# A change to a kernel

A Trainium2 kernel in raw Bass. Each change is traced through the code before it is run; then its result is given, and at the end why.

## The inputs

From the reference program:

~~~python
D_MODEL = 1024
BATCH = 1
SEQ = 128
DEPTH = 1
DEC_BATCH = 1
DEC_SEQ = 128
PAST_LEN = 128
GRID_W = 64
POOL_WIDTH = 512
POOL_GROUPS = 4
POOL_GROUP_DIM = POOL_WIDTH // POOL_GROUPS
POOL_WINDOWS = (2, 4, 8, 16)
RWKV_WIDTH = 512
RWKV_HEAD_SIZE = 64
RWKV_HEADS = RWKV_WIDTH // RWKV_HEAD_SIZE
DECAY_LORA = 64
AAA_LORA = 64
GATE_LORA = 128
N_EXPERTS = 32
TOP_K = 4
D_FF = 1024
SWIGLU_ALPHA = 1.702
SWIGLU_LIMIT = 7.0
RMS_EPS = 1e-6
GN_EPS = 1e-5 * RWKV_HEAD_SIZE
N_MOD = 6
OFF_R = POOL_WIDTH
OFF_MERGE = OFF_R + 3 * RWKV_WIDTH + 2 * DECAY_LORA + 2 * AAA_LORA + GATE_LORA
IN_COLS = OFF_MERGE + 2 * D_MODEL
SHIFT_COLS = OFF_MERGE - OFF_R
kernel_name = "pool_birwkv7_moe_prefix_dit"
~~~

The reference program's inputs, by name, type and shape:

~~~text
x_prompt: float32 [1, 128, 1024]
x_sample: float32 [1, 128, 1024]
state_fwd: float32 [1, 1, 8, 64, 64]
state_bwd: float32 [1, 1, 8, 64, 64]
c: float32 [1, 1024]
c_ctx: float32 [1024]
w_mod: float32 [1, 1024, 6144]
b_mod: float32 [1, 6144]
norm_mix_w: float32 [1, 1024]
w_in: float32 [1, 1024, 4480]
b_merge: float32 [1, 2048]
pool_w: float32 [1, 4, 128, 128]
pool_scale: float32 [1, 512]
w_pool_out: float32 [1, 512, 1024]
shift_mu: float32 [1, 1920]
decay_w0: float32 [1, 2, 512]
decay_w2: float32 [1, 2, 64, 512]
iclr_a0: float32 [1, 2, 512]
iclr_a2: float32 [1, 2, 64, 512]
gate_w2: float32 [1, 128, 512]
k_k: float32 [1, 512]
k_a: float32 [1, 512]
r_k: float32 [1, 8, 64]
ln_x_w: float32 [1, 512]
ln_x_b: float32 [1, 512]
w_rwkv_out: float32 [1, 512, 1024]
w_o: float32 [1, 1024, 1024]
norm_ffn_w: float32 [1, 1024]
router_w: float32 [1, 1024, 32]
router_b: float32 [1, 32]
expert_w_gu: float32 [1, 32, 1024, 2048]
expert_b_gu: float32 [1, 32, 2048]
expert_w_down: float32 [1, 32, 1024, 1024]
expert_b_down: float32 [1, 32, 1024]
norm_final_w: float32 [1024]
~~~

## The kernel

This version passes the check below. Parts that the changes do not touch are left out, as marked.

~~~python
import concourse.bass as bass
from concourse import mybir
from contextlib import ExitStack
F32 = mybir.dt.float32
I32 = mybir.dt.int32
U32 = mybir.dt.uint32
ALU = mybir.AluOpType
ACT = mybir.ActivationFunctionType
AX = mybir.AxisListType
P = 128
D = 1024
T = 128
NS = 2
# ... lines 14 to 24 left out
NE = 32
FF = 1024
SLOTS = 64
EXTRA = 16
ITEMS = NE + EXTRA + 1
# ... lines 30 to 45 left out
def front_chunks():
    out, at = [], {}
    def add(kind, i, slot):
# ... lines 49 to 67 left out
    for i in range(8):
        add("A", i, i)
    for n, k in enumerate((("R", 6), ("R", 7), ("B", 0), ("R", 2), ("B", 1), ("B", 2), ("R", 3), ("B", 3), ("B", 4), ("R", 0),
                           ("B", 5), ("B", 6), ("R", 1), ("B", 7), ("B", 8), ("R", 4), ("B", 9), ("B", 10), ("R", 5), ("B", 11),
                           ("B", 12))):
        add(k[0], k[1], n % FRING)
    for i in range(2):
        add("P", i, i)
    for i in range(13, 16):
        add("B", i, i - 8)
    for i, slot in enumerate((2, 3, 4, 5, 6, 7, 6, 7)):
        add("M", i, slot)
    add("PO", 0, 6)
    add("PO", 1, 7)
    add("RO", 0, 10)
    for i, slot in enumerate((0, 1, 4, 5)):
        add("WO", i, slot)
    add("RO", 1, 8)
# ... lines 86 to 96 left out
def trunk_kernel(nc, A, O, scratch):
    ctx = ExitStack()
    sems = {}
    def S(name):
        if name not in sems:
            sems[name] = ctx.enter_context(nc.semaphore(name))
        return sems[name]
# ... lines 104 to 107 left out
    ones = sb("ones", [P, P])
    upp = sb("upp", [P, P])
    mqr = sb("mqr", [P, 2, 2, P])
# ... lines 111 to 119 left out
    eidx = sb("eidx", [P, P])
# ... lines 121 to 141 left out
    stat = sb("stat", [P, 8])
# ... lines 143 to 197 left out
    x2t = bt[:].rearrange("p d s c t -> p (d s c t)").rearrange("p (s c) -> p s c", s=NS)
# ... lines 199 to 201 left out
    scale2 = area[:, 1024:3072].rearrange("p (s c) -> p s c", s=NS)
    shift2 = [area[:, 3072:4096], pr[:, 8:12, :].rearrange("p m t -> p (m t)")]
# ... lines 204 to 226 left out
    top8 = sb("top8", [P, NS, 8])
# ... lines 228 to 234 left out
    rank = sb("rank", [P, NS, NE])
# ... lines 236 to 239 left out
    cnt = sb("cnt", [NE, 8])
    fl = sb("fl", [NE, 3])
    posc = sb("posc", [NE, 3])
    oh16 = sb("oh16", [NE, 3, EXTRA])
    e16 = sb("e16", [NE, 2, EXTRA])
    item = sb("item", [1, ITEMS + 1], I32)
    base = sb("base", [P, ITEMS])
    fstat = sb("fstat", [P, 4])
    banks = [ctx.enter_context(nc.psum_tensor(f"bank{i}", [P, 512], F32)) for i in range(8)]
# ... lines 249 to 261 left out
    AFTER = {n: i + 1 for names in (
        ("prmT", "xnT", "prbT", "pcnt", "gate0", "gate1", "s0", "norm", "inorm", "vt0", "vt1", "rk", "pooled", "mixed"),
        ("grow", "mean", "var", "istd", "shift", "shiftb", "logits", "rank", "pos", "list")) for i, n in enumerate(names)}
    IDENT, MASKS, LISTS = 1, 2, 3
    block = ctx.enter_context(nc.Block())
    @block.sync
    def _(sp):
# ... lines 269 to 348 left out
        def expert(it, e):
            for u in range(NU):
                sp.wait_ge(S("chunk_used"), it * NU + (u + 1 - NU))
                expert_unit(e, u)
        with sp.Fori(1, NE - 1) as it:
            expert(it, it)
        sp.wait_ge(S("items_ready"), 1)
        n_items = sp.value_load(item[0:1, ITEMS:ITEMS + 1], min_val=NE, max_val=NE + EXTRA)
        with sp.Fori(NE - 1, n_items) as it:
            expert(it, sp.value_load(item[0:1, bass.ds(it, 1)], min_val=0, max_val=NE - 1))
        sp.wait_ge(S("stored"), 96)
    @block.gpsimd
    def _(pool):
        g = nc.gpsimd
        n = [0]
        def step(ins):
            n[0] += 1
            ins.then_inc(S("pool_step"), 1)
            pool.wait_ge(S("pool_step"), n[0])
        def signal(ins, name, count):
            ins.then_inc(S(name), 1)
            pool.wait_ge(S(name), count)
        def keep(dst, src, pattern, op, fill, b=0, cm=1):
            step(g.affine_select(out=dst, in_=src, compare_op=op, fill=fill, base=b, pattern=pattern,
                                 channel_multiplier=cm))
        def build_spread():
            step(g.memset(spread[:], 0.0))
            for q in range(NT):
                ins = g.affine_select(out=spread[:].rearrange("p (h c) -> p h c", h=2), in_=spread[:].rearrange("p (h c) -> p h c", h=2),
                                      compare_op=ALU.not_equal, fill=1.0, base=-32 * q, pattern=[[-1, 2], [0, HS]], channel_multiplier=1)
                if q < NT - 1:
                    step(ins)
            signal(ins, "spread_ready", 1)
        step(g.memset(ident[:], 0.0))
        step(g.memset(ones[:], 1.0))
        keep(ident[:], ident[:], [[-1, P]], ALU.not_equal, 1.0)
        step(g.memset(epsr[:], RMS_EPS))
        step(g.memset(epsg[:], GN_EPS))
        step(g.memset(cpad[:], 0.0))
        signal(g.memset(rowlo[:], 0.0), "consts_ready", IDENT)
        keep(upp[:], ones[:], [[1, P]], ALU.is_gt, 0.0, cm=-1)
        keep(mqr[:, 0, 0, :], ones[:], [[1, P]], ALU.is_gt, 0.0, cm=-1)
        keep(mqr[:, 0, 1, :], ones[:], [[1, P]], ALU.is_ge, 0.0, cm=-1)
        keep(mqr[:, 1, 0, :], ones[:], [[-1, P]], ALU.is_gt, 0.0)
        keep(mqr[:, 1, 1, :], ones[:], [[-1, P]], ALU.is_ge, 0.0)
        step(g.memset(rowlo[0:HS, :], 1.0))
        step(g.memset(hsum[:], 0.0))
        for h in range(2):
            r = slice(h * HS, (h + 1) * HS)
            step(g.memset(hsum[r, h:h + 1], 1.0))
        step(g.memset(bones[:], 0.0))
        step(g.memset(bmean[:], 0.0))
        for h in range(2):
            step(g.memset(bones[h * HS:(h + 1) * HS, h * HS:(h + 1) * HS], 1.0))
            step(g.memset(bmean[h * HS:(h + 1) * HS, h * HS:(h + 1) * HS], 1.0 / HS))
# ... lines 404 to 410 stand in the diff
        step(g.iota(iotai[:], [[0, P]], base=0, channel_multiplier=1))
        step(g.tensor_copy(eidx[:], iotai[:]))
        step(g.tensor_copy(iota3[:], iota2[:, 0:3]))
        step(g.iota(item[:, 0:NE], [[1, NE]], base=0, channel_multiplier=0))
        step(g.memset(item[:, NE:ITEMS + 1], 0))
        signal(g.tensor_scalar(thr3[:], iota2[:, 0:3], float(SLOTS), float(SLOTS), ALU.mult, ALU.add), "consts_ready", LISTS)
        pool.wait_ge(S("pu_mm"), 2)
        signal(g.memset(ring[:, 0:2, :], 0.0), "yz_ready", 1)
        def bonus(j):
            src = (bt, kt_)[j]
            for d in range(2):
                g.tensor_tensor(bfin[:, d, :, :], src[:, d, 0, :, :], fin[:, d, :].unsqueeze(2).to_broadcast([P, NT, T]),
                                ALU.mult).then_inc(S("bf_ready"), 1)
        pool.wait_ge(S("front_mm"), AFTER["rk"])
        pool.wait_ge(S("fin_ready"), 1)
        pool.wait_ge(S("scan_ops_ready"), 1)
        bonus(0)
        pool.wait_ge(S("bk_done"), 2)
        bonus(1)
        pool.wait_ge(S("merge_mm"), 8)
        signal(g.memset(ring[:, 4:6, :], 0.0), "yz_ready", 2)
        pool.wait_ge(S("grow_ready"), 1)
        pool.dma_start(scratch.rearrange("g s (k p) -> (g s k) p", p=P), grow).then_inc(S("gates_out"), 16)
        pool.wait_ge(S("gates_out"), 16)
        pool.wait_ge(S("x6_mm"), 2)
        step(g.memset(s0p, 0.0))
        for h in range(2):
            r = slice(h * HS, (h + 1) * HS)
            signal(g.tensor_copy(s0p[r, :, h, :], s0t[r, :, :]), "s0p_ready", h + 1)
        pool.wait_ge(S("y_mm"), 2)
        for s in range(NS):
            pool.dma_start(gbc[:, s, :], scratch[0, s:s + 1, :].to_broadcast([P, D])).then_inc(S("gbc_in"), 16)
        for s in range(NS):
            pool.dma_start(scale2[:, s, :], scratch[2, s:s + 1, :].to_broadcast([P, D])).then_inc(S("mod_in"), 16)
        for s in range(NS):
            pool.dma_start(shift2[s], scratch[3, s:s + 1, :].to_broadcast([P, D])).then_inc(S("mod_in"), 16)
        pool.wait_ge(S("yn_ready"), 1)
        signal(g.memset(zero, 0.0), "zero_ready", 1)
        for r in range(4):
# ... lines 450 to 456 stand in the diff
        pool.dma_start(wbuf, A["norm_final_w"].rearrange("(a n) -> a n", a=1).to_broadcast([P, D])).then_inc(S("wfin_in"), 16)
    @block.tensor
    def _(pe):
        mm = nc.tensor.matmul
        tr = nc.tensor.transpose
        pe.wait_ge(S("consts_ready"), IDENT)
        pe.wait_ge(S("rows_a_in"), 96)
        tr(banks[0][:, 0:96], rows_a[:], ident[0:96, 0:96]).then_inc(S("front_mm"), 1)
        for s in range(NS):
            pe.wait_ge(S("xn_ready"), s + 1)
            for k in range(KT):
                b = banks[1 + k // 2]
                last = tr(b[:, (k % 2) * TT + s * T:(k % 2) * TT + (s + 1) * T], xn[:, s, k * P:(k + 1) * P], ident[:])
        last.then_inc(S("front_mm"), 1)
        def mod_rows(kind, b, out, done):
            r = b % MC
            arrived(pe, AT[kind, b])
            w = ring_in(AT[kind, b])
            for k in range(2):
                for j in range(MG):
                    last = mm(out[32 * j:32 * (j + 1), :], cpad[:, 2 * r + k, :], w[:, k, j * MW:(j + 1) * MW],
                              start=(r + k == 0), stop=(r == MC - 1 and k == 1))
            last.then_inc(S(done), 1)
        def mod_turn(rows, out, done):
            for h in range(2):
                last = tr(out[:, h * P:(h + 1) * P], rows[:, h * P:(h + 1) * P], ident[:])
            last.then_inc(S(done), 1)
        pe.wait_ge(S("cpad_ready"), 1)
        for g in range(2):
            for r in range(MC):
                mod_rows("A", MC * g + r, banks[MODA_BANK[g]][:, 0:TT], "moda_mm")
                if g and r < MC - 1:
                    if r == 0:
                        pe.wait_ge(S("consts_ready"), MASKS)
                    mm(banks[6][:, :], ones[:], mqr[:].rearrange("p d k t -> p (d k t)"), start=True, stop=True)
# ... lines 492 to 515 left out
        pe.wait_ge(S("consts_ready"), MASKS)
        pe.wait_ge(S("mrow_ready"), 2)
        for _ in range(2):
            mm(banks[5][:, :], ones[:], mqr[:].rearrange("p d k t -> p (d k t)"), start=True, stop=True)
        mm(banks[5][:, :], ones[:], pband[:].rearrange("p g t -> p (g t)"), start=True, stop=True).then_inc(S("front_mm"), 1)
# ... lines 521 to 861 left out
        def grow_turn():
            pe.wait_ge(S("gcol_ready"), 1)
            pe.wait_ge(S("bk_ready"), 4)
            tr(banks[6][0:64, 0:P], gcol[:].rearrange("p g s k -> p (g s k)"), ident[:]).then_inc(S("late_mm"), 1)
# ... lines 866 to 900 left out
        last.then_inc(S("late_mm"), 1)
# ... lines 902 to 917 left out
        last.then_inc(S("late_mm"), 1)
# ... lines 919 to 924 left out
        last.then_inc(S("late_mm"), 1)
# ... lines 926 to 930 left out
        last.then_inc(S("late_mm"), 1)
        branch("RO", kk, "rout_mm", range(KT))
        pe.wait_ge(S("shift_ready"), 1)
        mm(banks[7][:, NE:NE + NS * NE], ones[0:NE, :], lg[0:NE, :, :].rearrange("p s e -> p (s e)"), start=True, stop=True).then_inc(S("late_mm"), 1)
        def x1_turn(c):
            for s in range(NS):
                pe.wait_ge(S("wo_used"), 2 * c + s + 1)
                for k in (2 * c, 2 * c + 1):
                    last = tr(banks[XT[2 * (c % 2) + k % 2]][:, s * T:(s + 1) * T], x[:, s, k * P:(k + 1) * P], ident[:])
            last.then_inc(S("x1t_mm"), 1)
        def logits(c):
            pe.wait_ge(S("x1a_ready"), c + 1)
            pe.wait_ge(S("x1d_ready"), c + 1)
            for k in (2 * c, 2 * c + 1):
                for s in range(NS):
                    last = mm(banks[4 + s][:, 0:NE], hnT[:, k, s * T:(s + 1) * T], rws[:, s, k, :], start=(k == 0), stop=(k == KT - 1))
            return last
        def zero_sums(j):
            mm(banks[j][:, :], zero, mqr[:].rearrange("p d k t -> p (d k t)"), start=True, stop=True)
        pe.wait_ge(S("rout_used"), KT)
        for c in range(4):
            arrived(pe, AT["WO", c])
            for s in range(NS):
                n = 2 * c + s
                if n >= 2:
                    pe.wait_ge(S("wo_used"), n - 1)
                for k in range(KT):
# ... lines 958 to 976 stand in the diff
        for s in range(NS):
            last = mm(banks[7][0:NE, 64:65], sel[:, s, :], ones[:, 0:1], start=(s == 0), stop=(s == 1))
        last.then_inc(S("late_mm"), 1)
        def gather():
            for s in range(NS):
                for h in range(2):
                    last = mm(banks[6][h * SLOTS:(h + 1) * SLOTS, :], p2[:, s, 0:SLOTS], x2t[:, s, h * 512:(h + 1) * 512],
                              start=(s == 0), stop=(s == NS - 1))
            last.then_inc(S("gathered"), 1)
        def gather_turn():
            for jj in range(2):
                for i in range(2):
# ... lines 989 to 1016 stand in the diff
                for h in range(2):
# ... lines 1018 to 1030 stand in the diff
            pe.wait_ge(S("pw_ready"), it + 1)
            for s in range(NS):
                last = tr(banks[7][:, s * T:(s + 1) * T], pw[:, s, :], ident[:])
            last.then_inc(S("pwt_done"), 1)
            pe.wait_ge(S("g_ready"), it + 1)
            for h in range(2):
                q = slice(h * NE, (h + 1) * NE)
                last = mm(G[h * SLOTS:(h + 1) * SLOTS, :], sele[q, :], bdn[q, :], start=True, stop=False)
            last.then_inc(S("sele_used"), 1)
            pe.wait_ge(S("act_ready"), it + 1)
            for i in range(4):
                last = tr(L[:, i * P:(i + 1) * P], act_[:, i::4], ident[:])
            last.then_inc(S("actT_done"), 1)
            pe.wait_ge(S("sel_ready"), it + 2)
            gather()
            pe.wait_ge(S("actT_ready"), it + 1)
            for u in range(DN_UNITS):
                j = 2 * (GU_UNITS + u)
                pe.wait_ge(S(f"slot{j}_full"), it * 16 + 16 * (FRONT_USES[j] + 1))
                w = ring[:, j:j + 2, :].rearrange("p g (i n) -> p (g i) n", i=2)
                for i in range(4):
                    for h in range(2):
                        last = mm(G[h * SLOTS:(h + 1) * SLOTS, :], actT[:, i, u, :], w[:, i, h * 512:(h + 1) * 512],
                                  start=False, stop=(u == DN_UNITS - 1 and i == 3))
                last.then_inc(S("chunk_used"), 1)
            pe.wait_ge(S("xgt_ready"), it + 2)
            gather_turn()
            pe.wait_ge(S("pwt_ready"), it + 1)
            pe.wait_ge(S("ysb_ready"), it + 1)
            for s in range(NS):
                for h in range(2):
                    r = slice(h * SLOTS, (h + 1) * SLOTS)
                    last = mm(banks[2 * s + h][:, :], pwt[r, s, :], ysb[r, :], start=False, stop=True, skip_group_check=True)
                last.then_inc(S(("scattered_ctx", "scattered_lat")[s]), 1)
# ... lines 1065 to 1071 stand in the diff
        with pe.Fori(NE - 1, n_items) as it:
            expert(it)
    @block.scalar
    def _(act):
        af = nc.scalar.activation
        act.wait_ge(S("x_in"), 32)
        act.wait_ge(S("consts_ready"), IDENT)
        for s in range(NS):
            af(junk[:, s, :], x[:, s, :], ACT.Square, accum_out=stat[:, s:s + 1]).then_inc(S("sq_done"), 1)
        act.wait_ge(S("sq_done"), 2)
        af(stat[:, 2:4], stat[:, 0:2], ACT.Sqrt, bias=epsr[:], scale=1.0 / D).then_inc(S("rms1_ready"), 1)
        act.wait_ge(S("prm_ready"), 1)
        af(csig[:].rearrange("p s k -> p (s k)"), prm[:, 0:16], ACT.Sigmoid).then_inc(S("csig_ready"), 1)
        for g in range(2):
            act.wait_ge(S("moda_mm"), MC * (g + 1))
            af(mrow_a[:, g, :], banks[MODA_BANK[g]][:, 0:TT], ACT.Copy).then_inc(S("mrow_ready"), 1)
        act.wait_ge(S("front_mm"), AFTER["xnT"])
        act.wait_ge(S("moda_ready"), 1)
        for k in range(4):
            for s in range(NS):
                o = (k % 2) * TT + s * T
                last = af(hnT[:, k, s * T:(s + 1) * T], banks[1 + k // 2][:, o:o + T], ACT.Identity,
                          bias=moda[:, 0, k, s:s + 1], scale=moda[:, 1, k, s:s + 1])
            last.then_inc(S("hna_ready"), 1)
        def raw_out(n):
            act.wait_ge(S("proj_done"), n + 1)
# ... lines 1098 to 1261 left out
        z_out(0, 1)
        u_out(0, 0)
        u_out(0, 1)
        z_out(1, 0)
        z_out(1, 1)
        act.wait_ge(S("state_mm"), 1)
        act.wait_ge(S("leaf_ready"), 2)
        for h in range(2):
            r = slice(h * HS, (h + 1) * HS)
            for dd in range(2):
                last = af(so[r, dd * NT:(dd + 1) * NT, :], banks[2 + dd][r, :].rearrange("p (q k) -> p q k", q=NT)[:, :, r], ACT.Copy)
        last.then_inc(S("state_copied"), 1)
        u_out(1, 0)
        u_out(1, 1)
        act.wait_ge(S("state_copied"), 1)
        for dd in range(2):
            for h in range(2):
                act.dma_start(O[2 + dd][0, 0].rearrange("(q h) v k -> h v q k", h=2)[h],
                              so[h * HS:(h + 1) * HS, dd * NT:(dd + 1) * NT, :]).then_inc(S("stored"), 16)
        act.wait_ge(S("late_mm"), AFTER["var"])
        act.wait_ge(S("y_evac"), 2)
        af(hst, banks[5][:, 0:TT], ACT.Sqrt, bias=epsg[:], scale=1.0 / HS).then_inc(S("gstd_ready"), 1)
        def x1_out(c):
            act.wait_ge(S("x1t_mm"), c + 1)
            af(hnT[:, 2 * c, :], banks[XT[2 * (c % 2)]][:, 0:TT], ACT.Copy).then_inc(S("x1a_ready"), 1)
        for n in range(8):
# ... lines 1288 to 1294 stand in the diff
        af(stat[:, 6:8], stat[:, 4:6], ACT.Sqrt, bias=epsr[:], scale=1.0 / D).then_inc(S("rms2_ready"), 1)
        act.wait_ge(S("top_ready"), 1)
        for s in range(NS):
            last = af(tw[:, s, :], top8[:, s, 0:4], ACT.Exp, bias=fstat[:, s:s + 1])
        last.then_inc(S("exp_ready"), 1)
        def gathered_out(n):
            act.wait_ge(S("gathered"), n)
            af(xgt, banks[6][:, :], ACT.Copy).then_inc(S("xgt_ready"), 1)
        def gather_turn_out(n):
            act.wait_ge(S("xgT_done"), n)
            af(xg.rearrange("p k h s -> p (k h s)"), banks[6][:, :], ACT.Copy).then_inc(S("xg_ready"), 1)
        gathered_out(1)
        gather_turn_out(1)
        def expert(it):
            act.wait_ge(S("g_ready"), it + 1)
            af(sgb, gsb, ACT.Sigmoid, scale=ALPHA).then_inc(S("sg_ready"), 1)
            act.wait_ge(S("pwt_done"), it + 1)
            af(pwt.rearrange("p s t -> p (s t)"), banks[7][:, 0:TT], ACT.Copy).then_inc(S("pwt_ready"), 1)
            gathered_out(it + 2)
            act.wait_ge(S("chunk_used"), it * NU + NU)
            af(ysb, banks[4][:, :], ACT.Copy).then_inc(S("ysb_ready"), 1)
            gather_turn_out(it + 2)
        with act.Fori(0, NE - 1) as it:
            expert(it)
        act.wait_ge(S("items_ready"), 1)
        n_items = act.value_load(item[0:1, ITEMS:ITEMS + 1], min_val=NE, max_val=NE + EXTRA)
        with act.Fori(NE - 1, n_items) as it:
            expert(it)
        for s in range(NS):
            act.wait_ge(S("res_ready"), s + 1)
            af(hnT[:, 4 * s:4 * s + 4, :].rearrange("p k t -> p (k t)"), x[:, s, :], ACT.Square, accum_out=fstat[:, s:s + 1]).then_inc(S("sq_done"), 1)
            act.wait_ge(S("sq_done"), 11 + s)
            af(fstat[:, 2 + s:3 + s], fstat[:, s:s + 1], ACT.Sqrt, bias=epsr[:], scale=1.0 / D).then_inc(S("rms3_ready"), 1)
# ... lines 1328 to 1331 left out
    def _(dve):
        v = nc.vector
        MUL, ADD, SUB = ALU.mult, ALU.add, ALU.subtract
        n = [0]
        def step(ins):
            n[0] += 1
            ins.then_inc(S("dve_step"), 1)
        def sync():
            dve.wait_ge(S("dve_step"), n[0])
        def own(ins):
            step(ins)
            sync()
        def last_of(name, count):
            dve.wait_ge(S(name), count)
# ... lines 1346 to 1352 left out
        own(v.reciprocal(stat[:, 0:2], stat[:, 2:4]))
        for s in range(NS):
            v.tensor_scalar(xn[:, s, :], x[:, s, :], stat[:, s:s + 1], None, MUL).then_inc(S("xn_ready"), 1)
        last_of("prm_ready", 1)
# ... lines 1357 to 1359 left out
        own(v.tensor_tensor(par2[:], par4[:, 0:2], par4[:, 2:4], ADD))
# ... lines 1361 to 1364 left out
        step(v.tensor_scalar(mu[:, 0, :], m15, -1.0, 1.0, MUL, ADD))
# ... lines 1366 to 1369 left out
        v.tensor_scalar(kam[:], prb[:, 31:35], -1.0, 1.0, MUL, ADD).then_inc(S("prb_ready"), 1)
        dve.wait_ge(S("modat_mm"), 2)
        for g in range(2):
            step(v.tensor_tensor(moda[:, g, :, :].rearrange("p (j h) s -> p h j s", h=2),
                                 banks[6][:, g * MW:(g + 1) * MW].rearrange("p (h j s) -> p h j s", h=2, j=MG)[:, :, :, 0:NS],
                                 prm[:, 16 + KT * g:16 + KT * (g + 1)].rearrange("p (j h) -> p h j", h=2).unsqueeze(3).to_broadcast([P, 2, MG, NS]), ADD))
        sync()
        v.scalar_tensor_tensor(moda[:, 1, :, :], moda[:, 1, :, :], 1.0, col(prm[:, 64:72], NS), ADD, MUL).then_inc(S("moda_ready"), 1)
        last_of("moda_ready", 1)
        dve.wait_ge(S("front_mm"), AFTER["xnT"])
        for k in range(4, KT):
            for s in range(NS):
                o = (k % 2) * TT + s * T
                last = v.tensor_scalar(hnT[:, k, s * T:(s + 1) * T], banks[1 + k // 2][:, o:o + T], moda[:, 1, k, s:s + 1],
                                       moda[:, 0, k, s:s + 1], MUL, ADD)
            last.then_inc(S("hnd_ready"), 1)
        dve.wait_ge(S("consts_ready"), MASKS)
        step(v.tensor_scalar(tri[:, 0, 0:T], mqr[:, 0, 0, :], rowlo[:], None, SUB))
        step(v.tensor_scalar(tri[:, 0, T:T + 1], ones[:, 0:1], rowlo[:], None, SUB))
        step(v.tensor_scalar(tri[:, 1, T:T + 1], rowlo[:], -1.0, None, ADD))
        v.tensor_scalar(tri[:, 1, 0:T], mqr[:, 1, 1, :], rowlo[:], -1.0, ADD, ADD).then_inc(S("tri_ready"), 1)
# ... lines 1391 to 1393 left out
        own(v.reciprocal(cbuf, banks[5][:, :]))
        own(v.tensor_tensor(pbf, pbf, cbuf, MUL))
        v.tensor_tensor(pband[:], pband[:], bc(ident[:], 4), SUB).then_inc(S("pband_ready"), 1)
        last_of("prb_ready", 1)
        sync()
        def mix(n):
# ... lines 1400 to 1404 left out
            def add(dst, src, j):
                return v.scalar_tensor_tensor(dst, src, mu[:, j, ct:ct + 1], dst, MUL, ADD)
            og, rg = o_[:, T:TT].rearrange("p (r c) -> p r c", c=GRID_W), r_[:, T:TT].rearrange("p (r c) -> p r c", c=GRID_W)
            step(add(o_[:, 1:T], r_[:, 0:T - 1], 1))
            own(add(og[:, :, 1:], rg[:, :, :-1], 3))
            step(add(o_[:, 0:T - 1], r_[:, 1:T], 2))
            own(add(og[:, :, :-1], rg[:, :, 1:], 4))
            own(add(og[:, 1:, :], rg[:, :-1, :], 5))
            add(og[:, :-1, :], rg[:, 1:, :], 6).then_inc(S("mix_done"), 1)
        def scan_ops(s):
# ... lines 1415 to 1425 left out
            last_of("scan_ops_ready", s + 1)
        for t in range(3):
            mix(t)
        for i in range(4):
            dve.wait_ge(S("z_done"), i % 2 + 1)
            v.tensor_tensor(sig[:, i // 2, i % 2, :], banks[4 + i][:, :], w0row[:, i // 2, :], ADD).then_inc(S("zb_ready"), 1)
        for t in range(3, 7):
            mix(t)
        last_of("mix_done", 7)
# ... lines 1435 to 1440 left out
        for d in range(2):
            for q in range(NT):
                step(v.tensor_scalar(kd[:, d, q, :], aa[:, d, q, :], prb[:, 31 + q:32 + q], kam[:, q:q + 1], MUL, ADD))
# ... lines 1444 to 1449 left out
        v.reciprocal(hst, hst).then_inc(S("inorm_ready"), 1)
# ... lines 1451 to 1458 left out
        last_of("mix_done", 11)
        last_of("kk_ready", 1)
# ... lines 1461 to 1469 left out
        v.tensor_copy(tick[:], ones[:, 0:1]).then_inc(S("fin_ready"), 1)
        for t in range(12, 15):
            mix(t)
        last_of("mix_done", RTILES)
        for i in range(4):
            dve.wait_ge(S("umat_mm"), i + 1)
            dve.wait_ge(S("cum_done"), 8)
            for h in range(2):
                v.tensor_tensor(Um[:, 8 * i + 4 * h:8 * i + 4 * h + 4, :], banks[U_BANK[i][h]][:].rearrange("p (i t) -> p i t", i=4),
                                bc(upp[:], 4), MUL).then_inc(S("umat_ev"), 1)
        sync()
        own(v.tensor_tensor(raw[:], kd[:, 0, :, :], kd[:, 1, :, :], ADD))
# ... lines 1482 to 1485 left out
        last_of("umat_ev", 8)
# ... lines 1487 to 1517 left out
            last = v.transpose(YTm[r, :, r].rearrange("p m c -> p c m"), Yn[r, :, :])
            if b < 3:
                step(last)
        last.then_inc(S("leaf_ready"), 1)
        dve.wait_ge(S("fill_used"), 8)
        own(v.tensor_tensor(modb[:].rearrange("p g k s -> p (g k) s"), modt[:].rearrange("p g k s -> p (g k) s"),
                            col(prm[:, 32:64], NS), ADD))
        step(v.scalar_tensor_tensor(modb[:, 2, :, :], modb[:, 2, :, :], 1.0, col(prm[:, 72:80], NS), ADD, MUL))
        sync()
        for gi, m in enumerate((0, 3, 2, 1)):
            last = v.tensor_copy(gcol[:, gi, :, :], modb[:, m, :, :].rearrange("p k s -> p s k"))
            if gi < 3:
                step(last)
        last.then_inc(S("gcol_ready"), 1)
        last_of("leaf_ready", 2)
        def y5_out(n):
            dve.wait_ge(S("x5_mm"), n + 1)
            for a in range(2):
                r, c = slice(a * HS + 32, (a + 1) * HS), slice(a * HS, a * HS + 32)
                last = v.tensor_scalar(Ym[r, 4 * n:4 * n + 4, c], banks[4 + n % 2][r, 0:TT].rearrange("p (q t) -> p q t", q=NT)[:, :, 0:32], -1.0, None, MUL)
                if a == 0:
                    step(last)
            last.then_inc(S("y5_ev"), 1)
        def kq_out(s, d):
            n = 2 * s + d
            dve.wait_ge(S("kq_mm"), 3 * n + 1)
# ... lines 1544 to 1549 stand in the diff
                    v.tensor_tensor(kqm(s, d)[:, h, 2 * p:2 * p + 2, :, :].rearrange("p q k t -> p q (k t)"),
                                    banks[4 + 2 * p + h][:].rearrange("p (q c) -> p q c", q=2),
                                    bc(mqr[:, d, :, :].rearrange("p k t -> p (k t)"), 2), MUL).then_inc(S("kq_ev"), 1)
        def y_out(s):
            dve.wait_ge(S("y_mm"), s + 1)
            v.tensor_tensor(kk[:, :, s * T:(s + 1) * T], banks[0][:].rearrange("p (q t) -> p q t", q=NT),
                            corr[:, :, s * T:(s + 1) * T], ADD).then_inc(S("y_evac"), 1)
        y5_out(0)
        y5_out(1)
        dve.wait_ge(S("late_mm"), AFTER["grow"])
        v.tensor_copy(grow, banks[6][0:64, 0:P]).then_inc(S("grow_ready"), 1)
        for i in range(2, 8):
# ... lines 1562 to 1572 stand in the diff
        def pair(ap, j):
            return ap[:, 2 * j:2 * j + 2, :].rearrange("p c t -> p (c t)")
        for j in range(2):
            step(v.tensor_tensor(pair(kk, j), pair(kk, j), banks[(4, 6)[j]][:, :], SUB))
        sync()
        v.tensor_tensor(raw[:], kk[:], kk[:], MUL).then_inc(S("ysq_ready"), 1)
        dve.wait_ge(S("gstd_ready"), 1)
        v.reciprocal(hst, hst).then_inc(S("istd_ready"), 1)
        def merge_pool(m):
            dve.wait_ge(S("pout_mm"), m + 1)
            v.tensor_tensor(ms[:, m, :], merge[:, m, :], banks[m % 4][:, 0:TT], MUL).then_inc(S("pout_used"), 1)
        for m in range(4):
            merge_pool(m)
        dve.wait_ge(S("late_mm"), AFTER["istd"])
        for q in range(NT):
            step(v.tensor_tensor(kk[:, q, :], kk[:, q, :], banks[4 + q][:, 0:TT], MUL))
        sync()
        for q in range(NT):
            step(v.tensor_scalar(kk[:, q, :], kk[:, q, :], prb[:, 39 + q:40 + q], prb[:, 43 + q:44 + q], MUL, ADD))
        sync()
        v.tensor_tensor(kk[:], kk[:], gate[:], MUL).then_inc(S("yn_ready"), 1)
        for m in range(4, KT):
            merge_pool(m)
        dve.wait_ge(S("late_mm"), AFTER["shift"])
        own(v.tensor_scalar(cnt[:, 4:4 + NS], banks[7][0:NE, 0:NS], rtb[:, 0:1], None, ADD))
        for s in range(NS):
            last = v.tensor_scalar(lg[0:NE, s, :], ident[0:NE, 0:NE], cnt[:, 4 + s:5 + s], None, MUL)
            if s == 0:
                step(last)
        last.then_inc(S("shift_ready"), 1)
        for s in range(NS):
            last = v.tensor_tensor(rws[:, s, :, :], rtw[:], modb[:, 2, :, s].unsqueeze(2).to_broadcast([P, KT, NE]), MUL)
            if s == 0:
                step(last)
        last.then_inc(S("rws_ready"), 1)
        last_of("yn_ready", 1)
        last_of("pout_used", KT)
        for m in range(KT):
            dve.wait_ge(S("rout_mm"), m + 1)
            own(v.tensor_tensor(gate[:, m % 4, :], merge[:, KT + m, :], banks[m % 4][:, 0:TT], MUL))
            v.tensor_tensor(ms[:, m, :], ms[:, m, :], gate[:, m % 4, :], ADD).then_inc(S("rout_used"), 1)
        dve.wait_ge(S("late_mm"), AFTER["shiftb"])
        step(v.tensor_copy(cst, banks[7][:, NE:NE + NS * NE].rearrange("p (s e) -> p s e", s=NS)))
        def x1_out(c):
            dve.wait_ge(S("x1t_mm"), c + 1)
            v.tensor_copy(hnT[:, 2 * c + 1, :], banks[XT[2 * (c % 2) + 1]][:, 0:TT]).then_inc(S("x1d_ready"), 1)
        dve.wait_ge(S("gbc_in"), 32)
        for c in range(4):
            for s in range(NS):
                i = 2 * c + s
                dve.wait_ge(S("wo_mm"), i + 1)
# ... lines 1624 to 1647 stand in the diff
            last.then_inc(S("sel_ready"), 1)
        def expert_row(e):
            v.tensor_copy(sele, quad[:, bass.ds(e, 1)].to_broadcast([P, SLOTS])).then_inc(S("sele_ready"), 1)
        dve.wait_ge(S("late_mm"), AFTER["logits"])
        for s in range(NS):
            step(v.scalar_tensor_tensor(lg[:, s, :], banks[4 + s][:, 0:NE], stat[:, 4 + s:5 + s], cst[:, s, :], MUL, ADD))
        sync()
# ... lines 1655 to 1661 stand in the diff
        own(v.tensor_copy(idxf[:], idx8[:]))
        dve.wait_ge(S("consts_ready"), LISTS)
        def over_choices(ap):
            return ap.unsqueeze(3).to_broadcast([P, NS, 4, NE])
        iot = iota2[:, 0:NE].unsqueeze(1).unsqueeze(1).to_broadcast([P, NS, 4, NE])
# ... lines 1667 to 1679 stand in the diff
        dve.wait_ge(S("late_mm"), AFTER["pos"])
        own(v.tensor_copy(cnt[:, 2:3], banks[7][0:NE, 65:66]))
        own(v.tensor_scalar(posc[:], iota3[0:NE, :], cnt[:, 2:3], None, ADD))
        for c in range(3):
            own(v.tensor_scalar(oh16[:, c, :], iota2[0:NE, 0:EXTRA], posc[:, c:c + 1], fl[:, c:c + 1], ALU.is_equal, MUL))
        step(v.tensor_tensor(e16[:, 0, :], oh16[:, 0, :], oh16[:, 1, :], ADD))
        own(v.scalar_tensor_tensor(e16[:, 1, :], oh16[:, 1, :], 2.0, oh16[:, 0, :], MUL, ADD))
        step(v.tensor_tensor(e16[:, 0, :], e16[:, 0, :], oh16[:, 2, :], ADD))
        own(v.scalar_tensor_tensor(e16[:, 1, :], oh16[:, 2, :], 3.0, e16[:, 1, :], MUL, ADD))
        v.tensor_scalar(e16[:, 1, :], e16[:, 1, :], float(SLOTS), None, MUL).then_inc(S("e16_ready"), 1)
        dve.wait_ge(S("exp_ready"), 1)
        own(v.reduce_sum(fstat[:, 2:4], tw[:], axis=AX.X))
        own(v.reciprocal(fstat[:, 2:4], fstat[:, 2:4]))
        own(v.tensor_tensor(twn[:], tw[:], fstat[:, 2:4].unsqueeze(2).to_broadcast([P, NS, 4]), MUL))
        own(v.tensor_tensor(cw4, oh4, over_choices(twn[:]), MUL))
# ... lines 1695 to 1701 stand in the diff
        n_items = dve.value_load(item[0:1, ITEMS:ITEMS + 1], min_val=NE, max_val=NE + EXTRA)
        with dve.Fori(0, n_items) as it:
            e = dve.value_load(item[0:1, bass.ds(it, 1)], min_val=0, max_val=NE - 1)
            nxt = dve.value_load(item[0:1, bass.ds(it + 1, 1)], min_val=0, max_val=NE - 1)
            dve.wait_ge(S("sel_ready"), it + 1)
            for s in range(NS):
                last = v.tensor_scalar(pw[:, s, :], p2[:, s, :], comb[:, s, bass.ds(e, 1)], None, MUL)
            last.then_inc(S("pw_ready"), 1)
            dve.wait_ge(S("pw_ready"), it + 1)
            dve.wait_ge(S("gathered"), it + 1)
            choose(it + 1, nxt)
            dve.wait_ge(S("g_mm"), it + 1)
            v.tensor_scalar(gsb, banks[4][:, :], LIMIT, None, ALU.min).then_inc(S("g_ready"), 1)
            dve.wait_ge(S("g_ready"), it + 1)
            dve.wait_ge(S("sg_ready"), it + 1)
            v.tensor_tensor(sgb, gsb, sgb, MUL).then_inc(S("gl_done"), 1)
            dve.wait_ge(S("chunk_used"), it * NU + GU_UNITS)
            v.tensor_scalar(lcb, banks[5][:, :], LIMIT, -LIMIT, ALU.min, ALU.max).then_inc(S("lin_done"), 1)
            dve.wait_ge(S("lin_done"), it + 1)
            dve.wait_ge(S("gl_done"), it + 1)
            v.scalar_tensor_tensor(act_, lcb, 1.0, sgb, ADD, MUL).then_inc(S("act_ready"), 1)
            dve.wait_ge(S("actT_done"), it + 1)
            v.tensor_copy(actT.rearrange("p j h s -> p (j h s)"), banks[5][:, :]).then_inc(S("actT_ready"), 1)
            dve.wait_ge(S("sele_used"), it + 1)
            expert_row(nxt)
        dve.wait_ge(S("gbc_in"), 64)
        dve.wait_ge(S("wfin_in"), 16)
        for s in range(NS):
            dve.wait_ge(S(("scattered_ctx", "scattered_lat")[s]), n_items)
            for h in range(2):
                cs = slice(512 * h, 512 * h + 512)
                step(v.tensor_tensor(gbc[:, s, cs], gbc[:, s, cs], banks[2 * s + h][:, :], MUL))
            sync()
            v.tensor_tensor(x[:, s, :], x[:, s, :], gbc[:, s, :], ADD).then_inc(S("res_ready"), 1)
        for s in range(NS):
            dve.wait_ge(S("rms3_ready"), s + 1)
            own(v.reciprocal(fstat[:, 2 + s:3 + s], fstat[:, 2 + s:3 + s]))
            last_of("res_ready", s + 1)
            v.scalar_tensor_tensor(x[:, s, :], x[:, s, :], fstat[:, 2 + s:3 + s], wbuf, MUL, MUL).then_inc(S("out_ready"), 1)
# ... lines 1741 to 1762 left out
~~~

## The check

Each version is built for the chip and then run in the instruction-level simulator with its race detector on. The run must end, and the outputs must be finite and agree with the reference within bounds. A version can fail by a data race, a semaphore race, a deadlock, NaN or inf, wrong values, a read of memory that it has not written, or a refusal by the build. The simulator fills memory that was never written with NaN and refuses most reads of bytes that still belong to an earlier tile. The race detector takes semaphore waits and drains, with what follows from them, as order. Queue order serves between TensorE's matmuls and transposes, except in the row-tile case below; on another engine it does not order a compute instruction's write after an earlier compute instruction's read, whatever the distance. It also counts as data races, when nothing orders them, two engines on one PSUM bank and 32-partition quadrant, reads included; two matmuls from different row tiles of one tiling mode into one bank and quadrant; and two Pool instructions in which different Q7 cores both read or both write the same 16 partitions, the cores being counted from each operand's start partition. A wait on an engine's compute instruction covers its earlier compute instructions. Most reads of SBUF or PSUM bytes last written under another tensor's name are refused, padding included.

## Change 1, to the kernel above

~~~diff
--- before.py
+++ after.py
@@ -404,7 +404,7 @@
         for i, w in enumerate(WINDOWS):
             keep(pband[:, i, :], ones[:], [[-1, P]], ALU.is_ge, 0.0, b=w // 2)
             keep(pband[:, i, :], pband[:, i, :], [[1, P]], ALU.is_gt, 0.0, b=w // 2, cm=-1)
-        signal(g.memset(base[:], 0.0), "consts_ready", MASKS)
+        signal(g.memset(base[:], 1.0), "consts_ready", MASKS)
         build_spread()
         step(g.iota(iotai[:], [[0, 2], [1, SLOTS]], base=0, channel_multiplier=0))
         step(g.tensor_copy(iota2[:], iotai[:]))
@@ -450,7 +450,9 @@
             pool.dma_start(bgu[r * NE:(r + 1) * NE, :], A["expert_b_gu"][0][:, r * 512:(r + 1) * 512]).then_inc(S("bgu_in"), 16)
         for r in range(2):
             pool.dma_start(bdn[r * NE:(r + 1) * NE, :], A["expert_b_down"][0][:, r * 512:(r + 1) * 512]).then_inc(S("bdn_in"), 16)
-        pool.wait_ge(S("wo_used"), 8)
+        pool.wait_ge(S("r2_ready"), 1)
+        step(g.tensor_scalar(x2t[:, 1, :], x2t[:, 1, :], stat[:, 5:6], None, ALU.mult))
+        g.tensor_tensor(x2t[:, 1, :], x2t[:, 1, :], shift2[1], ALU.add).then_inc(S("x2_ready"), 1)
         for s in range(NS):
             pool.dma_start(gbc[:, s, :], scratch[1, s:s + 1, :].to_broadcast([P, D])).then_inc(S("gbc_in"), 16)
         pool.wait_ge(S("x2_ready"), 2)
@@ -958,19 +960,17 @@
                     last = mm(banks[n % 2][:, 0:256], ms[:, k, s * T:(s + 1) * T], ring_in(AT["WO", c])[:, k, :],
                               start=(k == 0), stop=(k == KT - 1))
                 last.then_inc(S("wo_mm"), 1)
+                if c and s == 0:
+                    x1_turn(c - 1)
             if c == 1:
                 pe.wait_ge(S("rws_ready"), 1)
             if c:
-                x1_turn(c - 1)
-            if c >= 2:
-                logits(c - 2)
+                logits(c - 1)
         x1_turn(3)
-        logits(2)
+        logits(3).then_inc(S("late_mm"), 1)
         pe.wait_ge(S("zero_ready"), 1)
-        zero_sums(0)
-        logits(3).then_inc(S("late_mm"), 1)
-        zero_sums(1)
-        zero_sums(2)
+        for j in range(3):
+            zero_sums(j)
         pe.wait_ge(S("sel_done"), 1)
         mm(banks[6][:, 0:2 * NE], upp[:], sel[:].rearrange("p s e -> p (s e)"), start=True, stop=True)
         mm(banks[6][:, NE:2 * NE], ones[:], sel[:, 0, :], start=False, stop=True, skip_group_check=True)
@@ -989,28 +989,30 @@
                     c = 2 * jj + i
                     last = tr(banks[6][:, c * P:(c + 1) * P], xgt[:, 2 * P * jj + i:2 * P * (jj + 1):2], ident[:])
             last.then_inc(S("xgT_done"), 1)
-        pe.wait_ge(S("extra_ready"), 1)
-        mm(banks[7][0:NE, 65:66], upp[0:NE, 0:NE], cnt[:, 1:2], start=True, stop=True)
-        mm(banks[7][:, 66:67], ones[0:NE, :], cnt[:, 1:2], start=True, stop=True).then_inc(S("late_mm"), 1)
-        pe.wait_ge(S("x2_ready"), 2)
-        pe.wait_ge(S("sel_ready"), 1)
-        gather()
-        pe.wait_ge(S("e16_ready"), 1)
-        mm(banks[7][:, 96:96 + EXTRA], eidx[0:NE, :], e16[:, 0, :], start=True, stop=True)
-        mm(banks[7][:, 128:128 + EXTRA], ones[0:NE, :], e16[:, 1, :], start=True, stop=True).then_inc(S("late_mm"), 1)
-        zero_sums(3)
         G, L = banks[4], banks[5]
-        pe.wait_ge(S("xgt_ready"), 1)
-        gather_turn()
         def up_bias(b, r):
             for h in range(2):
                 q = slice((r + h) * NE, (r + h + 1) * NE)
                 mm(b[h * SLOTS:(h + 1) * SLOTS, :], sele[q, :], bgu[q, :], start=True, stop=False)
+        mm(banks[5][:, 256:512], ones[:], mqr[:, 0, :, :].rearrange("p k t -> p (k t)"), start=True, stop=True)
+        pe.wait_ge(S("x2_ready"), 2)
+        pe.wait_ge(S("sel_ready"), 1)
+        gather()
+        pe.wait_ge(S("extra_ready"), 1)
+        mm(banks[7][0:NE, 65:66], upp[0:NE, 0:NE], cnt[:, 1:2], start=True, stop=True)
+        mm(banks[7][:, 66:67], ones[0:NE, :], cnt[:, 1:2], start=True, stop=True).then_inc(S("late_mm"), 1)
         pe.wait_ge(S("bgu_in"), 64)
         pe.wait_ge(S("bdn_in"), 32)
         pe.wait_ge(S("sele_ready"), 1)
         up_bias(L, 2)
         up_bias(G, 0)
+        pe.wait_ge(S("xgt_ready"), 1)
+        gather_turn()
+        zero_sums(3)
+        def list_mm():
+            pe.wait_ge(S("e16_ready"), 1)
+            mm(banks[7][:, 96:96 + EXTRA], eidx[0:NE, :], e16[:, 0, :], start=True, stop=True)
+            mm(banks[7][:, 128:128 + EXTRA], ones[0:NE, :], e16[:, 1, :], start=True, stop=True).then_inc(S("late_mm"), 1)
         def up_part(u, b, o):
             w = ring[:, 2 * u:2 * u + 2, :]
             for i in range(2):
@@ -1018,13 +1020,15 @@
                     last = mm(b[h * SLOTS:(h + 1) * SLOTS, :], xg[:, 2 * (u % 2) + i, u // 2, :], w[:, i, o + h * 512:o + (h + 1) * 512],
                               start=False, stop=(u == GU_UNITS - 1 and i == 1))
             return last
-        def expert(it):
+        def expert(it, first=False):
             pe.wait_ge(S("xg_ready"), it + 1)
             for u in range(GU_UNITS):
                 pe.wait_ge(S(f"slot{2 * u}_full"), it * 16 + 16 * (FRONT_USES[2 * u] + 1))
                 last = up_part(u, G, 0)
                 if u < 2:
                     up_part(u, L, FF).then_inc(S("chunk_used"), 1)
+                    if first and u == 0:
+                        list_mm()
             last.then_inc(S("g_mm"), 1)
             for u in range(2, GU_UNITS):
                 up_part(u, L, FF).then_inc(S("chunk_used"), 1)
@@ -1065,7 +1069,8 @@
             pe.wait_ge(S("sele_ready"), it + 2)
             up_bias(L, 2)
             up_bias(G, 0)
-        with pe.Fori(0, NE - 1) as it:
+        expert(0, first=True)
+        with pe.Fori(1, NE - 1) as it:
             expert(it)
         pe.wait_ge(S("items_ready"), 1)
         n_items = pe.value_load(item[0:1, ITEMS:ITEMS + 1], min_val=NE, max_val=NE + EXTRA)
@@ -1288,7 +1293,7 @@
             c, s = n // 2, n % 2
             act.wait_ge(S("wo_used"), n + 1)
             af(sqj[n], x[:, s, 256 * c:256 * (c + 1)], ACT.Square, accum_out=sqp[:, s, c:c + 1]).then_inc(S("sq_done"), 1)
-            if c and s:
+            if c and s == 0:
                 x1_out(c - 1)
         x1_out(3)
         act.wait_ge(S("sqsum_ready"), 1)
@@ -1544,6 +1549,8 @@
             for h in range(2):
                 v.tensor_tensor(qbm(s)[:, d, h, :, :], banks[2 + h][:].rearrange("p (q t) -> p q t", q=NT), bc(mqr[:, d, 1, :], NT),
                                 MUL).then_inc(S("kq_ev"), 1)
+        def kq_state_out(s, d):
+            n = 2 * s + d
             for p in range(2):
                 dve.wait_ge(S("kq_mm"), 3 * n + p + 2)
                 for h in range(2):
@@ -1562,11 +1569,15 @@
             y5_out(i)
         dve.wait_ge(S("merge_mm"), 16)
         kq_out(0, 0)
+        kq_state_out(0, 0)
         kq_out(0, 1)
+        kq_state_out(0, 1)
         dve.wait_ge(S("m6_mm"), 4)
         kq_out(1, 0)
+        kq_state_out(1, 0)
         kq_out(1, 1)
         y_out(0)
+        kq_state_out(1, 1)
         y_out(1)
         last_of("y_evac", 2)
         dve.wait_ge(S("late_mm"), AFTER["mean"])
@@ -1624,24 +1635,24 @@
                 cs = slice(256 * c, 256 * c + 256)
                 own(v.tensor_tensor(corr[:, i % 4, :], banks[i % 2][:, 0:256], gbc[:, s, cs], MUL))
                 v.tensor_tensor(x[:, s, cs], x[:, s, cs], corr[:, i % 4, :], ADD).then_inc(S("wo_used"), 1)
+                if c and s == 0:
+                    x1_out(c - 1)
             if c == 0:
                 dve.wait_ge(S("mod_in"), 64)
-            if c:
-                x1_out(c - 1)
             if c < 3:
                 last_of("wo_used", 2 * c + 2)
                 for s in range(NS):
                     step(v.tensor_tensor(x2t[:, s, cs], x[:, s, cs], scale2[:, s, cs], MUL))
         x1_out(3)
-        last_of("wo_used", 8)
-        for s in range(NS):
-            step(v.tensor_tensor(x2t[:, s, cs], x[:, s, cs], scale2[:, s, cs], MUL))
         dve.wait_ge(S("sq_done"), 10)
         v.reduce_sum(stat[:, 4:6], sqp, axis=AX.X).then_inc(S("sqsum_ready"), 1)
+        last_of("wo_used", 8)
+        for s in range(NS):
+            step(v.tensor_tensor(x2t[:, s, cs], x[:, s, cs], scale2[:, s, cs], MUL))
         dve.wait_ge(S("rms2_ready"), 1)
-        own(v.reciprocal(stat[:, 4:6], stat[:, 6:8]))
-        def x2_out(s):
-            v.scalar_tensor_tensor(x2t[:, s, :], x2t[:, s, :], stat[:, 4 + s:5 + s], shift2[s], MUL, ADD).then_inc(S("x2_ready"), 1)
+        sync()
+        v.reciprocal(stat[:, 4:6], stat[:, 6:8]).then_inc(S("r2_ready"), 1)
+        last_of("r2_ready", 1)
         def choose(n, e):
             for s in range(NS):
                 last = v.tensor_scalar(p2[:, s, :], iota2[:], base[:, bass.ds(n, 1)], rank[:, s, bass.ds(e, 1)], ADD, ALU.is_equal)
@@ -1655,7 +1666,6 @@
         for s in range(NS):
             step(v.max(top8[:, s, :], lg[:, s, :]))
         sync()
-        v.tensor_scalar(fstat[:, 0:2], top8[:, :, 0], -1.0, None, MUL).then_inc(S("top_ready"), 1)
         for s in range(NS):
             step(v.max_index(idx8[:, s, :], top8[:, s, :], lg[:, s, :]))
         sync()
@@ -1667,13 +1677,12 @@
         own(v.tensor_tensor(oh4, iot, over_choices(idxf[:, :, 0:4]), ALU.is_equal))
         v.reduce_sum(sel[:], oh4.rearrange("p s j e -> p s e j"), axis=AX.X).then_inc(S("sel_done"), 1)
         last_of("sel_done", 1)
-        x2_out(0)
+        v.scalar_tensor_tensor(x2t[:, 0, :], x2t[:, 0, :], stat[:, 4:5], shift2[0], MUL, ADD).then_inc(S("x2_ready"), 1)
         dve.wait_ge(S("late_mm"), AFTER["rank"])
         own(v.scalar_tensor_tensor(rank[:], banks[6][:, 0:2 * NE].rearrange("p (s e) -> p s e", s=NS), 1.0, sel[:], ADD, MUL))
-        own(v.tensor_scalar(rank[:], rank[:], -1.0, None, ADD))
         choose(0, 0)
-        x2_out(1)
         expert_row(0)
+        v.tensor_scalar(fstat[:, 0:2], top8[:, :, 0], -1.0, None, MUL).then_inc(S("top_ready"), 1)
         own(v.tensor_copy(cnt[:, 0:1], banks[7][0:NE, 64:65]))
         own(v.tensor_scalar(fl[:], thr3[0:NE, :], cnt[:, 0:1], None, ALU.is_lt))
         v.reduce_sum(cnt[:, 1:2], fl[:], axis=AX.X).then_inc(S("extra_ready"), 1)
@@ -1695,7 +1704,7 @@
         v.reduce_sum(comb[:], cw4.rearrange("p s j e -> p s e j"), axis=AX.X).then_inc(S("comb_ready"), 1)
         dve.wait_ge(S("late_mm"), AFTER["list"])
         step(v.tensor_copy(item[0:1, NE:NE + EXTRA], banks[7][0:1, 96:96 + EXTRA]))
-        step(v.tensor_copy(base[:, NE:NE + EXTRA], banks[7][:, 128:128 + EXTRA]))
+        step(v.tensor_scalar(base[:, NE:NE + EXTRA], banks[7][:, 128:128 + EXTRA], 1.0, None, ADD))
         own(v.tensor_scalar(item[0:1, ITEMS:ITEMS + 1], banks[7][0:1, 66:67], float(NE), None, ADD))
         v.tensor_copy(tick[:], ones[:, 0:1]).then_inc(S("items_ready"), 1)
         dve.wait_ge(S("items_ready"), 1)
~~~

### Trace

1. Hunks in order.
- Pool: `base` memset 0.0 becomes 1.0.
- Pool: the `wo_used>=8` wait becomes `r2_ready>=1`; two new Pool ops on `x2t[:, 1, :]` read `stat[:, 5:6]` and `shift2[1]`; the second increments `x2_ready`.
- PE WO loop: `x1_turn(c - 1)` moves after the s==0 matmuls; `logits(c - 1)`; `zero_sums(0..2)` follow `logits(3)`.
- PE: new matmul into `banks[5][:, 256:512]`; `gather`, the pos matmuls (bank 7), `up_bias`, `gather_turn` and `zero_sums(3)` are reordered; the list matmuls become `list_mm`.
- PE: `expert(0, first=True)` is peeled and calls `list_mm` at u=0; `Fori(1, NE - 1)`.
- ACT: `x1_out(c - 1)` at s==0.
- DVE: `kq_out` split; `kq_state_out(1, 1)` follows `y_out(0)`.
- DVE: `x1_out` at s==0; `reduce_sum` into `stat[:, 4:6]` earlier; new `r2_ready`.
- DVE: the `top_ready` op moves later; the `rank` -1 is dropped; `x2_out(1)` is removed; the `base` copy gains +1.

2. Values. `choose` tests `iota2 + base == rank`. Before: base 0, rank `(prefix+1)*sel - 1`. After: base 1, rank `(prefix+1)*sel`. A chosen token with prefix 0 has rank 1 and matches slot 0. An unchosen token has rank 0, and `iota2 + base >= 1` never matches. Extras: 64, 128, 192 become 65, 129, 193 through `1.0, None, ADD`. Column 48 keeps 1.0. The test is the same one shifted by one.

3. WO loop, deadlock? c=1: PE s=0 (n=2) needs `wo_used>=1`, gives `wo_mm` 3; `x1_turn(0)` needs `wo_used` 1, 2. DVE i=2 needs `wo_mm>=3`, gives `wo_used` 3, then `x1_out(0)` needs `x1t_mm>=1`. ACT n=2 needs `wo_used>=3`, then `x1_out(0)`. PE n=3 needs `wo_used>=2`; `logits(0)` needs `x1a_ready`, `x1d_ready` at 1, both available. c=3: `x1_turn(2)` needs 5, 6; `logits(2)` needs 3; `x1_turn(3)` needs 7, 8; `logits(3)` needs 4. Every wait is reachable.
XT bank reuse: `x1_turn(2)` rewrites the banks of `x1_turn(0)`; `logits(0)` and `logits(1)` stand earlier on PE with waits that cover both readers. `x1_turn(3)` follows `logits(1)`'s waits at 2. The values of `XT` are left out.

4. New matmul into `banks[5][:, 256:512]`, shapes [128,128] against [128,256], legal. The prior reader of bank 5 is DVE's `lg` op on `banks[4 + s]`, followed by `sync()` and later `sel_done`, for which PE waits earlier. Its `start=True` clears bank 5's bits; `up_bias(L, 2)` opens with `start=True` over all 512 columns, so nothing stale is summed.

5. Bank 6. `gather` overwrites the rank result. DVE's rank op is `own`, `choose(0, 0)` follows, and PE waits `sel_ready>=1` first. `gather_turn` keeps `xgt_ready>=1`. Ordered.

6. Bank 7. The pos matmuls wait `extra_ready`, which follows the `own` read of column 64. `list_mm` waits `e16_ready`, after the `own` read of column 65. Column 66 is read later by DVE; the Trainium skill, PSUM — Partial Sum Buffer, states that `first_mm` clears bits and leaves data. The later `pw` transposes wait `pw_ready`, raised after `items_ready`. `late_mm` order stays logits, rank, pos, list.
Deadlock around `list_mm`? `e16_ready` needs `late_mm` at pos, issued before `expert(0)`. `xg_ready>=1` needs ACT past `top_ready`; DVE raises that after `expert_row(0)` without any PE wait later than rank. No cycle.

7. `fstat[:, 0:2]` is written later; ACT reads it after `top_ready`. `stat[:, 4:6]`: `reduce_sum`, ACT Sqrt, `rms2_ready`, reciprocal, then `last_of("r2_ready", 1)` before DVE's later reads. Chain intact.

8. `kq` split: `kq_state_out(1, 1)` now runs after `y_out(0)`, and `kq_ev` keeps its order. The PE lines that raise `y_mm` and wait on `kq_ev` are left out; no finding is drawn from them.

9. New Pool ops. All operands are SBUF and start at partition 0, so each Q7 core stays on its 16 partitions. `r2_ready` follows `sync()`, which covers the DVE writes of `x2t[:, 1, cs]` for c=0..3. `shift2[1]` is written by DMA under `mod_in`; DVE waited `mod_in>=64` before `r2_ready`. `step` orders the two Pool ops. `stat[:, 5:6]` is then only read by both engines.

10. `x2_ready` counts. Two increments: DVE (s=0) and Pool (s=1), in either order. The printed waiters, PE and Pool, both wait for 2, which needs both. Pool's wait at 2 also covers its own read of `shift2[1]` before the `wbuf` DMA. No printed wait at 1 exists.

11. The removed wait `wo_used>=8` guarded the DMAs of `scratch[1]` into `gbc`. Last readers of `gbc[:, s, cs]` are the `own(...)` multiplies at i=6, 7, before `r2_ready`, so the write-after-read is covered by the new wait.
Do the DMAs overtake the unwaited Pool `tensor_tensor` before them? That op touches `x2t[:, 1, :]` and `shift2[1]` (`pr[:, 8:12, :]`). The DMAs write `gbc`, whose definition is left out. The passing code issued these DMAs after `wo_used>=8` while DVE still had to read `x2t`, `scale2` and `shift2` with nothing ordering them, so `gbc` cannot overlap those bytes.

12. `gbc_in` waits. DVE waits 32, later 64. The third and fourth DMAs issue after `r2_ready`, which follows DVE's wait at 32, so 32 can only be met by the first two.

13. Peeled expert. With `it=0` as a Python integer: `xg_ready>=1`, `sel_ready>=2`, slot waits at `16 * (FRONT_USES + 1)`, same values as trip 0 of the old loop. `chunk_used` increments are unchanged; `list_mm` returns nothing and `last` still holds `up_part(u, G, 0)` for `g_mm`. Trip 30 ends the first loop, trip 31 starts the second. Inside the open G and L groups `list_mm` writes only bank 7.

14. Row tiles in the new PE order. Pos matmuls use K=32 rows 0–31 into bank 7. `up_bias(L, 2)` uses rows 64–95 and 96–127 into bank 5 partitions 0–63 and 64–127, distinct quadrants; `up_bias(G, 0)` writes bank 4. `list_mm` uses the same row tile as pos in bank 7. The new bank 5 matmul before `up_bias(L, 2)` is full-array, a different tiling mode, so queue order serves. `up_bias(G, 0)` on bank 4 follows DVE's logits read through `sel_done`.

15. `zero_sums(0..2)`: bank 0/1 readers end at `wo_used` 8, waited in `x1_turn(3)`; the XT readers end at `x1a_ready`/`x1d_ready` 4, waited in `logits(3)`. Moving `zero_sums(0)` later only adds order toward these earlier readers.

16. Weighing. No printed line shows a fault in values, order or counts. The riskiest new access is Pool's in-place update of `x2t[:, 1, :]` with `stat[:, 5:6]`, closed by `pool.wait_ge(S("r2_ready"), 1)` after DVE's `sync()`, and on the reading side by `pe.wait_ge(S("x2_ready"), 2)`. The open remainder is step 8, where `y_out(0)` ahead of `kq_state_out(1, 1)` depends on unseen PE waits and could deadlock. The forecast is a pass.

Verdict before the run: it passes the check (chance of passing: 70 in 100).

### Result

The version passed the check. It also gave the right result on a Trainium2 chip.

## Why change 1 passed

A near version failed with a data race:

~~~text
PsumBankConflict: PSUM bank conflict (core 0): DVE READ(bank7) and the earlier PE WRITE(bank7) both use PSUM bank 7, partitions 0-31, and nothing orders them: the earlier instruction is PE instruction #1306 and engine DVE is only synchronized with PE instructions through #1305.
Prior Instruction I-2129 :  PE Matmult out=[dt.float32@bank7_set+256:[[512, 128], [1, 256]]] in=[dt.float32@mqr_set:[[512, 128], [1, 256]], dt.float32@ones_set:[[128, 128], [1, 128]]] start_tensor_calc=True stop_tensor_calc=True tile_size=(128, 128) tile_position=(0, 0) 
[cut]
~~~

From that version to this one:

~~~diff
--- before.py
+++ after.py
@@ -995,5 +995,5 @@
                 q = slice((r + h) * NE, (r + h + 1) * NE)
                 mm(b[h * SLOTS:(h + 1) * SLOTS, :], sele[q, :], bgu[q, :], start=True, stop=False)
-        mm(banks[7][:, 256:512], ones[:], mqr[:, 0, :, :].rearrange("p k t -> p (k t)"), start=True, stop=True)
+        mm(banks[5][:, 256:512], ones[:], mqr[:, 0, :, :].rearrange("p k t -> p (k t)"), start=True, stop=True)
         pe.wait_ge(S("x2_ready"), 2)
         pe.wait_ge(S("sel_ready"), 1)
~~~

The most fragile line is the added matmul `mm(banks[5][:, 256:512], ones[:], mqr[:, 0, :, :]...)`. It has no wait of its own and writes all 128 partitions, so the bank choice decides safety. The rule is in the message and in the Trainium skill, PSUM — Partial Sum Buffer: two engines on one bank and quadrant collide even at different columns.

The near version aimed it at `banks[7][:, 256:512]`, directly after the count matmul into `banks[7][0:NE, 64:65]` that raises `late_mm`. This fits the message: I-2129 is PE #1306, and DVE is synchronized only through #1305. The DVE read is likely `tensor_copy(cnt[:, 0:1], banks[7][0:NE, 64:65])` on partitions 0-31, whose last PE wait is `AFTER["rank"]`. Columns 256 to 511 and column 64 are disjoint, but the bank is shared. The passing kernel has the same read, and there the next write to bank 7 waits for `extra_ready`.

Bank 5 is idle at that point. DVE's `lg` read of `banks[4 + s]` precedes `sync()` and `sel_done`, and `pe.wait_ge(S("sel_done"), 1)` stands before the new matmul. The next printed reader, the clamp into `lcb`, waits on `chunk_used`, which later PE matmuls raise. The near version on the chip: not run.

The trace in hindsight. Step 4 decided it by closing the bank 5 matmul with `sel_done`. It did not check the next reader, which `chunk_used` orders. Step 16 ranked Pool's update of `x2t[:, 1, :]` as the riskiest access, while the near version broke on the bank of the step 4 matmul.

Three steps met left-out lines: step 3 (`XT`), step 8 (the PE waits around `y_mm` and `kq_ev`, from which it drew no finding) and step 11 (the layout of `gbc`, inferred from the passing code). The pass settles that `y_out(0)` ahead of `kq_state_out(1, 1)` does not deadlock, and that the detector finds no race on `gbc` or the `XT` banks.

To carry over. When a matmul without its own wait is inserted after a PE signal, list every DVE or ACT read of its PSUM bank and quadrants that this signal releases, whatever the columns. Place the matmul in a bank whose last reader PE has already waited for and whose next reader waits on a later PE increment.
